# A change to a kernel

A Trainium2 kernel in Tile. Each change is traced through the code before it is run; then its result is given, and at the end why.

## The inputs

From the reference program:

~~~python
D_MODEL = 1024
BATCH = 1
SEQ = 256
DEPTH = 2
CHUNK = 64
N_MIXERS = 2
N_ATTN_LAYERS = (DEPTH + 1) // 2
N_REC_LAYERS = DEPTH // 2
N_HEADS = 16
HEAD_DIM = D_MODEL // N_HEADS
LEFT_CHUNKS = 8
BAND_CHUNKS = LEFT_CHUNKS + 1
BAND = BAND_CHUNKS * CHUNK
MAX_REL_DIST = 128
N_REL = 2 * MAX_REL_DIST + 1
NEG_INF = -1e30
D_RNN = D_MODEL
N_RG_BLOCKS = 8
RG_BLOCK = D_RNN // N_RG_BLOCKS
CONV_WIDTH = 4
RG_C = 8.0
D_FF = 4 * D_MODEL
RMS_EPS = 1e-6
DEPTH_2 = 1
HEAD_DIM_2 = 64
ATTN_WIDTH = D_MODEL // 2
N_ATTN_HEADS = ATTN_WIDTH // HEAD_DIM_2
N_KV_HEADS = 2
KV_WIDTH = N_KV_HEADS * HEAD_DIM_2
WINDOW = 128
BLOCK = 128
ROPE_THETA = 500000.0
ROTARY_DIM = HEAD_DIM_2 // 4
POOL_WINDOWS = (2, 4, 8, 16)
N_POOL_GROUPS = len(POOL_WINDOWS)
POOL_WIDTH = D_MODEL // 2
POOL_GROUP_WIDTH = POOL_WIDTH // N_POOL_GROUPS
MIX_WIDTH = ATTN_WIDTH + POOL_WIDTH
IN_WIDTH = ATTN_WIDTH + 2 * KV_WIDTH + POOL_WIDTH
D_FF_2 = 2816
EPS = 1e-6
_drawn_inputs = setup_inputs
def setup_inputs(seed=0):
    out = dict(first_inputs(seed))
    for name, value in second_inputs(seed + 1).items():
        if name != "x":
            out[name + "_2"] = value
    return out
def setup_inputs(seed=0):
    import zlib
    import numpy as np
    out = dict(_drawn_inputs(seed))
    spreads = {}
    factors = {'rec_b_ga': 28.226,
     'rec_b_gx': 8.0,
     'rec_b_o': 4.418,
     'sink_logits_2': 30.501,
     'ffn2_norm_2': 3.067}
    for name, (base, spread) in spreads.items():
        noise = np.random.default_rng([zlib.crc32(name.encode()), seed]).standard_normal(out[name].shape)
        drawn = base * np.exp(spread * noise) if base else spread * noise
        out[name] = jnp.asarray(drawn.astype(out[name].dtype))
    for name, factor in factors.items():
        out[name] = (out[name] * factor).astype(out[name].dtype)
    return out
~~~

## The kernel

This version passes the check below. Parts that the changes do not touch are left out, as marked.

~~~python
from collections import deque
from contextlib import ExitStack, contextmanager, nullcontext
import concourse.bass as bass
import concourse.tile as tile
from concourse import mybir
from concourse._compat import with_exitstack
from concourse.masks import make_identity
F32 = mybir.dt.float32
F32R = mybir.dt.float32r
AF = mybir.ActivationFunctionType
ALU = mybir.AluOpType
P = 128
T = 256
D = 1024
KD = D // P
EPS = 1e-6
NEG = -1e30
MOST = 3.0e38
NFF = 32
NFF2 = 22
URGENT = 1000
WHOLE = slice(0, 512)
HALVES = slice(0, 256), slice(256, 512)
AHEAD = 3
AFTER = ((3, 4), (4, 6))
TAIL = 5
T_N = (5, 6)
PARKED = {4: 0, 8: 1, 12: 2, 20: 3}
C_BIN, C_CW, C_CB, C_BGA, C_BGX, C_AP, C_PS = 0, 16, 48, 56, 64, 72, 80
N_COL = 84
R_MIX0, R_MLP0, R_MIX1, R_MLP1, R_FIN, R_FFN1, R_MIX2, R_FFN2, R_FIN2, R_BO = range(10)
def flat(ap):
    return ap.rearrange("p t n -> p (t n)")
def blk(x, n):
    return x[:, n * T : (n + 1) * T]
def run(gen):
    for _ in gen:
        pass
def weave(gen, n, side, late=0):
    done = 0
    for i, _ in enumerate(gen):
        upto = min(len(side), max(i + 1 - late, 0) * len(side) // n)
        while done < upto:
            side[done]()
            done += 1
    for f in side[done:]:
        f()
def rest():
    pass
class Core:
    def __init__(self, ctx, tc, a):
        self.tc = tc
        self.nc = nc = tc.nc
        self.a = a
        def pool(name, bufs, **kw):
            return ctx.enter_context(tc.tile_pool(name=name, bufs=bufs, **kw))
        self.const = pool("const", 1)
        self.raw = pool("raw", 4)
# ... lines 59 to 67 left out
        self.ps = pool("ps", 8, space=bass.MemoryType.PSUM)
        self.ident = self.const.tile([P, P], F32, name="ident")
        make_identity(nc, self.ident)
        self.mhalf = self.const.tile([P, 1], F32, name="mhalf")
        nc.vector.memset(self.mhalf, -0.5)
        self.h = [self.const.tile([P, D], F32, name=f"h{t}") for t in range(2)]
        self.plan, self.at, self.loaded, self.fetched = [], {}, 0, 0
        self.high, self.low, self.held, self.hold = {}, {}, deque(), False
        self.side, self.step = deque(), 0
        self.primed, self.home, self.limit, self.gate = [], {}, None, None
    def psum(self, name):
        return self.ps.tile([P, 512], F32, tag="ps", name=name)
    def slot(self, name):
        return self.big.tile([P, 2048], F32, tag="big", name=name)
    def split(self, hi, lo, src):
        high = self.nc.scalar.activation(hi, src, AF.Copy).ins
        return high, self.rest(lo, src, hi)
    def rest(self, lo, src, hi):
        return self.nc.vector.tensor_tensor(
            out=lo, in0=src, in1=hi.bitcast(F32), op=ALU.subtract
        ).ins
    def planned(self, name, src, n=1024):
        for i in range(src.shape[0]):
            self.at[name, i] = len(self.plan)
            self.plan.append((name, i, src[i], n))
    def load(self, upto):
        while self.loaded < min(len(self.plan), upto, self.limit or upto):
            nm, j, src, n = self.plan[self.loaded]
            if (nm, j) in self.high:
                self.loaded += 1
                continue
            self.fetch(self.loaded + 1)
            raw = self.home.pop((nm, j))
            hi = self.wh.tile([P, 1024], F32R, tag="wh", name=f"wh_{nm}_{j}")
            self.nc.scalar.activation(hi[:, :n], raw[:, :n], AF.Copy)
            self.high[nm, j] = hi
            self.held.append((nm, j, n, raw, hi))
            if not self.hold:
                self.lows()
            self.loaded += 1
    def park(self, name, i):
        src = self.plan[self.at[name, i]][2]
        raw = self.raw.tile([P, 1024], F32, tag="raw", name=f"raw_{name}_{i}")
        self.fed = self.nc.sync.dma_start(raw, src).ins
        both = self.big.tile([P, 2048], F32R, tag="big", name=f"wp_{name}_{i}")
        hi, lo = both[:, :1024], both[:, 1024:]
        self.split(hi, lo, raw)
        self.high[name, i], self.low[name, i] = hi, lo
    def fetch(self, upto):
        for i in range(max(self.loaded, self.fetched), upto):
            nm, j, src, n = self.plan[i]
            raw = self.raw.tile([P, 1024], F32, tag="raw", name=f"raw_{nm}_{j}")
            self.fed = self.nc.sync.dma_start(raw[:, :n], src).ins
            self.home[nm, j] = raw
            self.fetched = i + 1
    def lows(self, n=None):
        while self.held and n != 0:
            n = n and n - 1
            nm, j, n, raw, hi = self.held.popleft()
            lo = self.wl.tile([P, 1024], F32R, tag="wl", name=f"wl_{nm}_{j}")
            self.rest(lo[:, :n], raw[:, :n], hi[:, :n])
            self.low[nm, j] = lo
    def weights(self, name, i, low=False):
        self.load(self.at[name, i] + (1 if self.hold else 1 + AHEAD))
        if low and (name, i) not in self.low:
            self.lows()
        return (self.low if low else self.high)[name, i]
    def approach(self, name, i):
        self.end = self.at[name, i] + 1
        while self.end < len(self.plan) and self.plan[self.end][:2] in self.high:
            self.end += 1
        self.fetch(self.end + 2)
        with self.tc.issue_after(self.gate) if self.gate is not None else nullcontext():
            self.load(self.end + 2)
        self.hold, self.gate = True, None
    def nearer(self, n):
        with self.tc.issue_after(self.squared):
            self.load(self.end + n)
    def release(self):
        if self.hold:
            self.hold = False
            with self.behind():
                self.lows()
    @contextmanager
    def behind(self):
        with self.tc.issue_after(self.turned[0]), self.tc.issue_after(self.turned[1]):
            yield
    def urgent(self):
        return self.tc.high_priority(offset=URGENT)
    def first(self, f):
        with self.urgent():
            f()
    def prime(self, func, after=None):
        o = self.sm.tile([P, 1], F32, tag="prime", name=f"prime_{len(self.primed)}")
        self.primed.append(func)
        with self.tc.issue_after(after) if after is not None else nullcontext():
            self.nc.scalar.activation(o, self.mhalf, func)
    def gain(self, row, name):
        t = self.gb.tile([P, D], F32, tag="gb", name=name)
        with self.tc.issue_after(self.fed):
            self.nc.sync.dma_start(t, self.a["rows"][row : row + 1, :].to_broadcast([P, D]))
        return [t[:, n * 512 : (n + 1) * 512] for n in range(2)]
    def spread(self, row, name):
        nc = self.nc
        one = self.const.tile([1, P], F32, name="one")
        nc.vector.memset(one, 1.0)
        t = self.gb.tile([P, D], F32, tag="gb", name=f"row_{name}")
        nc.sync.dma_start(t[0:1, :], self.a["rows"][row : row + 1, :])
        out = []
        for n in range(2):
            out.append(self.psum(f"{name}_{n}"))
            nc.tensor.matmul(out[n], one, t[0:1, n * 512 : (n + 1) * 512], start=True, stop=True)
        return out
    def b_gen(self, xt, blocks, evac, fill=0, mid=(), late=(3, 4), whole=None):
        nc = self.nc
        def high(ps, chunk, fb, j, t=None):
            hi = self.weights(chunk[0], 2 * chunk[1] + j).rearrange("p (k n) -> p k n", n=256)
            for kk in range(4):
                k = 4 * j + kk
                if t is None:
                    o, x = ps, xt[:, k].rearrange("p t s n -> p (t s n)")
                else:
                    o, x = ps[:, t * T : (t + 1) * T], xt[:, k, t].rearrange("p s n -> p (s n)")
                nc.tensor.matmul(
                    o, hi[:, kk, fb * P : (fb + 1) * P], x, start=k == 0 and t != 1, stop=False
                )
        def low(ps, chunk, fb, j):
            lo = self.weights(chunk[0], 2 * chunk[1] + j, True).rearrange("p (k n) -> p k n", n=256)
            o = ps.rearrange("p (t s n) -> p t s n", t=2, s=2)[:, :, 0, :]
            for kk in range(4):
                k = 4 * j + kk
                nc.tensor.matmul(
                    o, lo[:, kk, fb * P : (fb + 1) * P], xt[:, k, :, 0, :], start=False, stop=k == KD - 1
                )
        def summed(ps, chunk, fb, j):
            hi, lo = (
                self.weights(chunk[0], 2 * chunk[1] + j, low).rearrange("p (k n) -> p k n", n=256)
                for low in (False, True)
            )
            for kk in range(4):
                k = 4 * j + kk
                for w, part in ((hi, 0), (hi, 1), (lo, 0)):
                    nc.tensor.matmul(
                        ps, w[:, kk, fb * P : (fb + 1) * P], xt[:, k, :, part, :],
                        start=k == 0 and w is hi and not part, stop=k == KD - 1 and w is lo,
                    )
        def done(chunk, fb, ps):
            evac(chunk[0], chunk[2] + fb, ps.rearrange("p (t s n) -> p t s n", t=2, s=2))
        mid = list(mid)
        first = [(c, fb) for c in blocks[:fill] for fb in range(2)]
        acc = []
        for i, (c, fb) in enumerate(first):
# ... lines 220 to 233 left out
        for i, ((c, fb), ps) in enumerate(zip(first, acc)):
# ... lines 235 to 266 left out
    def join(self, out, ps, name, bias=None, scale=1.0):
        nc = self.nc
        tb = self.tmp.tile([P, 2, P], F32, tag="tb", name=f"tb_{name}")
        if bias is None:
            nc.scalar.activation(tb, ps[:, :, 1, :], AF.Copy, scale=scale)
        else:
            nc.scalar.activation(tb, ps[:, :, 1, :], AF.Identity, bias=bias)
        if scale == 1.0:
            nc.vector.tensor_tensor(out=out, in0=ps[:, :, 0, :], in1=tb, op=ALU.add)
        else:
            nc.vector.scalar_tensor_tensor(
                out=out, in0=ps[:, :, 0, :], scalar=scale, in1=tb, op0=ALU.mult, op1=ALU.add
            )
    def stationary(self, name, src):
        parts = {}
        def chunk(i):
            if i not in parts:
                hl = [
                    self.lhs.tile([P, 512], F32R, tag=f"l{s}", name=f"l{s}_{name}_{i}") for s in range(2)
                ]
                with self.urgent():
                    self.split(hl[0], hl[1], src(i))
                parts[i] = hl
            return parts[i]
        def lhs(k, t, s):
            return chunk(k // 2)[s][:, (k % 2) * T + t * P : (k % 2) * T + (t + 1) * P]
        return lhs
    def a_gen(self, name, nk, lhs, evac, head=0, mid=(), tail=4, hook=(), late=0, half=False):
        nc = self.nc
        acc = {}
        def bank(t, n):
            if (t, n) not in acc:
                acc[t, n] = self.psum(f"a_{name}_{t}{n}")
            return acc[t, n]
        def high(k, t, n, part):
            w = self.weights(name, k)[:, n * 512 : (n + 1) * 512]
            nc.tensor.matmul(bank(t, n), lhs(k, t, part), w, start=k == 0 and not part, stop=False)
        def low(k, t, n):
            w = self.weights(name, k, True)[:, n * 512 : (n + 1) * 512]
            nc.tensor.matmul(bank(t, n), lhs(k, t, 0), w, start=False, stop=k == nk - 1)
        def mm(k, t, n):
            high(k, t, n, 0)
            high(k, t, n, 1)
            low(k, t, n)
        mid, hook = list(mid), list(hook)
        for t in range(2 if head else 0):
            for k in range(head):
                for part in range(2):
                    for n in range(2):
                        high(k, t, n, part)
                for n in range(2 if k else 0):
                    low(k - 1, t, n)
                if t == 0 and k >= head - 2 and mid:
                    mid.pop(0)()
                yield
            for n in range(2):
                low(head - 1, t, n)
        for f in mid:
            f()
        for k in range(head, nk - tail):
            for t in range(2):
                for n in range(2):
                    mm(k, t, n)
                yield
        normed = bool(hook)
        if normed:
            self.approach(name, nk - 1)
        for t in range(2):
            for n in range(2):
                for i, k in enumerate(range(nk - tail, nk)):
                    mm(k, t, n)
                    if t == 1 and n == 1 and i >= late and hook:
                        hook.pop(0)()
                        if not hook:
                            with self.urgent(), self.behind():
                                evac(1, 0, bank(1, 0), WHOLE)
                    if k == nk - 1 and not (hook and t and not n):
                        with self.urgent():
                            for cc in HALVES if half and t and n else (WHOLE,):
                                evac(t, n, bank(t, n)[:, cc], cc)
                        if normed:
                            self.nearer(AFTER[t][n])
                    yield
    def later(self, delay, f):
        self.side.append((self.step + delay, f))
    def stepped(self, gen):
        for _ in gen:
            self.step += 1
            while self.side and self.side[0][0] <= self.step:
                self.side.popleft()[1]()
            yield
    def flush(self):
        while self.side:
            self.side.popleft()[1]()
class Norm:
    def __init__(self, c, row, name, scale=None, spread=False):
        self.c, self.name, self.scale = c, name, scale
        self.g = (c.spread if spread else c.gain)(row, f"g_{name}")
        self.sums, self.hn = {}, {}
        self.x = None
    def evac(self, t, n, ps, cc=WHOLE):
        c, nc = self.c, self.c.nc
        h = self.part(c.h[t], n, cc)
        if self.scale is None:
            nc.vector.tensor_tensor(out=h, in0=ps, in1=h, op=ALU.add)
        else:
            nc.vector.scalar_tensor_tensor(
                out=h, in0=ps, scalar=self.scale, in1=h, op0=ALU.mult, op1=ALU.add
            )
        self.stat(t, n, cc)
        if n == 1 and cc.stop == 512:
            self.finish(t)
    def part(self, x, n, cc=WHOLE):
        return x[:, n * 512 + cc.start : n * 512 + cc.stop]
    def token(self, t):
        if t not in self.hn:
            self.hn[t] = self.c.tok.tile([P, D], F32, tag="hn", name=f"hn_{self.name}{t}")
        return self.hn[t]
    def stat(self, t, n, cc=WHOLE):
        self.square(t, self.part(self.c.h[t], n, cc), self.part(self.token(t), n, cc))
    def square(self, t, x, junk, i=0):
        c = self.c
        parts = self.sums.setdefault((t, i), [])
        ss = c.sm.tile([P, 1], F32, tag=f"ss{i}", name=f"ss{i}_{self.name}{t}_{len(parts)}", bufs=6)
        c.squared = c.nc.scalar.activation(
            junk, x, AF.Square, scale=1.0 / 32.0, accum_out=ss
        ).ins
        parts.append(ss)
    def sum(self, t, i=0, least=EPS):
        c = self.c
        parts = self.sums.pop((t, i))
        v = c.sm.tile([P, 1], F32, tag=f"v{i}", name=f"v{i}_{self.name}{t}")
        c.nc.vector.scalar_tensor_tensor(
            out=v, in0=parts[0], scalar=least, in1=parts[1], op0=ALU.add, op1=ALU.add
        )
        for ss in parts[2:]:
            c.nc.vector.tensor_tensor(out=v, in0=v, in1=ss, op=ALU.add)
        return v
    def power(self, v, name):
        r = self.c.sm.tile([P, 1], F32, tag="r", name=f"r_{name}")
        self.c.nc.gpsimd.tensor_tensor(out=r, in0=v, in1=self.c.mhalf, op=ALU.pow)
        return r
    def finish(self, t):
        r = self.power(self.sum(t), f"{self.name}{t}")
        for n in range(2):
            self.c.nc.vector.scalar_tensor_tensor(
                out=self.part(self.hn[t], n), in0=self.part(self.c.h[t], n), scalar=r, in1=self.g[n],
                op0=ALU.mult, op1=ALU.mult,
            )
    def turned(self, t):
        def half(n):
            c = self.c
            if self.x is None:
                self.x = c.xt.tile([P, KD, 2, 2, P], F32R, tag="xt", name=f"xt_{self.name}")
            ps = c.psum(f"tr_{self.name}{t}_{n}")
            for i in range(4):
                c.nc.tensor.transpose(
                    ps[:, i * P : (i + 1) * P], self.hn[t][:, n * 512 + i * P : n * 512 + (i + 1) * P],
                    c.ident,
                )
            k = slice(4 * n, 4 * n + 4)
            with c.urgent():
                c.turned = c.split(
                    self.x[:, k, t, 0, :], self.x[:, k, t, 1, :], ps.rearrange("p (k n) -> p k n", n=P)
                )
        return [lambda: half(0), lambda: half(1)]
class Norm2(Norm):
    def __init__(self, c, row, row2, name):
        super().__init__(c, row, name)
        self.g2 = c.gain(row2, f"g2_{name}")
        self.r = {}
    def evac(self, t, n, ps, cc=WHOLE):
        c, nc = self.c, self.c.nc
        h, hn = (self.part(x, n, cc) for x in (c.h[t], self.token(t)))
        nc.vector.tensor_tensor(out=hn, in0=ps, in1=h, op=ALU.add)
        nc.vector.tensor_tensor(out=h, in0=hn, in1=self.g[n][:, cc], op=ALU.mult)
        for i, src in enumerate((hn, h)):
            junk = c.tmp.tile([P, 512], F32, tag="s", name=f"junk{i}_{self.name}{t}{n}{cc.start}", bufs=4)
            self.square(t, src, junk[:, cc], i)
        if n == 1 and cc.stop == 512:
            self.finish(t)
    def finish(self, t):
        c, nc = self.c, self.c.nc
        v, u = self.sum(t), self.sum(t, 1, 0.0)
        w = c.sm.tile([P, 1], F32, tag="w", name=f"w_{self.name}{t}")
        nc.vector.scalar_tensor_tensor(out=w, in0=v, scalar=EPS, in1=u, op0=ALU.mult, op1=ALU.add)
        r12 = self.power(w, f"{self.name}{t}_2")
        self.r[t] = self.power(v, f"{self.name}{t}")
        for n in range(2):
            nc.vector.scalar_tensor_tensor(
                out=self.part(self.hn[t], n), in0=self.part(c.h[t], n), scalar=r12, in1=self.g2[n],
                op0=ALU.mult, op1=ALU.mult,
            )
    def turned(self, t):
        first, second = super().turned(t)
        def after():
            second()
            with self.c.behind():
                for u in range(2):
                    self.c.nc.scalar.activation(self.c.h[u], self.c.h[u], AF.Copy, scale=self.r[u])
        return [first, after if t else second]
class Last(Norm):
    def __init__(self, c, row, name, out, scale):
        super().__init__(c, row, name, scale)
        self.out = out
    def stat(self, t, n, cc=WHOLE):
        c, nc = self.c, self.c.nc
        h = self.part(c.h[t], n, cc)
        junk = c.tmp.tile([P, 512], F32, tag="s", name=f"junk_{self.name}{t}{n}{cc.start}", bufs=4)
        if t and n and cc.start:
            parts = self.sums[t, 0]
            ss = c.sm.tile([P, 1], F32, tag="ss0", name=f"ss0_{self.name}_last", bufs=6)
# ... lines 479 to 487 left out
    def gained(self, t, n):
        self.c.nc.vector.tensor_tensor(
            out=self.part(self.token(t), n), in0=self.part(self.c.h[t], n), in1=self.g[n], op=ALU.mult
        )
    def finish(self, t):
        nc = self.c.nc
        r = self.power(self.sum(t), f"{self.name}{t}")
        if t:
            self.gained(t, 1)
        for n in (1, 0):
            hn = self.part(self.hn[t], n)
            if n:
                nc.vector.tensor_scalar_mul(hn, hn, r)
            else:
                nc.scalar.activation(hn, hn, AF.Copy, scale=r)
            nc.sync.dma_start(self.out[0, t * P : (t + 1) * P, n * 512 : (n + 1) * 512], hn)
@with_exitstack
def forward(ctx: ExitStack, tc, a, out):
    nc = tc.nc
    c = Core(ctx, tc, a)
    ctx.enter_context(tc.manual_schedule(engines={mybir.EngineType.PE}))
    def fetch(t):
        for n in range(2):
            cc = slice(n * 512, (n + 1) * 512)
            nc.sync.dma_start(c.h[t][:, cc], a["x"][0, t * P : (t + 1) * P, cc])
    norm = Norm(c, R_MIX0, "mix0", spread=True)
    fetch(0)
    c.planned("v", a["w_v"])
    with c.urgent():
        for n in range(2):
            norm.stat(0, n)
        norm.finish(0)
    c.hold = True
    c.load(1)
    for i, f in enumerate(norm.turned(0)):
        f()
        with c.behind():
            if not i:
                c.lows()
            else:
                c.hold = False
            c.load(2 + i)
            if not i:
                fetch(1)
    with c.urgent(), c.behind():
        for n in range(2):
            norm.stat(1, n)
# ... lines 535 to 539 left out
    def mlp_plan(i):
        c.planned(f"m{i}", a["w_m1"][i])
        c.planned(f"n{i}", a["w_m2"][i])
    def ffn_plan(i):
        for j in range(NFF2 // 2):
            c.planned(f"g{i}_{j}", a[f"w_g{i}"][2 * j : 2 * j + 2])
            c.planned(f"u{i}_{j}", a[f"w_u{i}"][2 * j : 2 * j + 2])
        c.planned(f"d{i}", a[f"w_d{i}"])
# ... lines 548 to 552 left out
    for half in range(2):
        c.planned(f"i{half}", a["w_qkv2"][4 * half : 4 * half + 4], 768)
        c.planned(f"p{half}", a["w_pc"][2 * half : 2 * half + 2])
    c.planned("mo", a["w_mo"])
    ffn_plan(2)
    cols = c.const.tile([P, N_COL], F32, name="cols")
    norm = attention(c, norm, cols)
    norm = mlp(c, 0, norm, lambda: Norm(c, R_MIX1, "mix1"))
    norm = recurrent(c, norm, cols)
    norm = mlp(c, 1, norm, lambda: Norm2(c, R_FIN, R_FFN1, "ffn1"))
    norm = ffn(c, 1, norm, lambda: Norm(c, R_MIX2, "mix2", 0.5))
    norm = mixer(c, norm, cols)
    ffn(c, 2, norm, lambda: Last(c, R_FIN2, "fin2", out, 0.5))
def attention(c, norm, cols):
    nc, a = c.nc, c.a
    xt = norm.x
    vt = c.slot("vt")
    def evac_v(t, n, ps, cc):
        nc.scalar.activation(vt[:, t * D + n * 512 : t * D + (n + 1) * 512], ps, AF.Copy)
    run(c.a_gen(
        "v", KD, lambda k, t, s: xt[:, k, t, s, :], evac_v, head=5, mid=norm.turned(1), tail=3,
    ))
    qt, kt, ot = c.slot("qt"), c.slot("kt"), c.slot("ot")
    bias = [c.slot(f"bias{i}") for i in range(2)]
    for i in range(2):
        nc.sync.dma_start(bias[i], a["bias"][i])
        nc.gpsimd.memset(bias[i].rearrange("p (h u) -> p h u", u=T)[0:64, :, 192:256], NEG)
    def evac(name, f, ps):
        dst = blk(qt if name[0] == "q" else kt, f)
        with c.urgent():
            c.join(
                dst.rearrange("p (t n) -> p t n", n=P), ps, f"{name}_{f}",
                scale=0.125 if name[0] == "q" else 1.0,
            )
    state = {}
    def scores(f):
        ps = [c.psum(f"s_{f}_{e}") for e in range(2)]
        for t in (1, 0):
            for e in range(2):
                p0 = e * 64
                q, k = blk(qt, f)[p0 : p0 + 64, :], blk(kt, f)[p0 : p0 + 64, :]
                nc.tensor.matmul(
                    ps[e][:, t * 128 : t * 256 + 128], q[:, t * 128 : (t + 1) * 128],
                    k[:, 0 : (t + 1) * 128], start=True, stop=True,
                )
        for e in range(2):
            hd = 2 * f + e
            b = blk(bias[hd // 8], hd % 8)
            s = c.tmp.tile([P, 512], F32, tag="s", name=f"sc_{hd}", bufs=4)
            nm, sums, rc = (c.sm.tile([P, 2], F32, tag=f"a{i}", name=f"a{i}_{hd}") for i in range(3))
            parts = ((0, slice(0, 128), b[:, 128:256]), (1, slice(128, 384), b))
            for t, cc, bb in parts:
                nc.vector.tensor_tensor_reduce(
                    out=s[:, cc], in0=ps[e][:, cc], in1=bb, scale=-1.0, scalar=MOST,
                    op0=ALU.add, op1=ALU.min, accum_out=nm[:, t : t + 1],
                )
            for t, cc, bb in parts:
                nc.scalar.activation(
                    s[:, cc], s[:, cc], AF.Exp, bias=nm[:, t : t + 1], scale=-1.0,
                    accum_out=sums[:, t : t + 1],
                )
            nc.vector.reciprocal(out=rc, in_=sums)
            for t, cc, bb in parts:
                nc.vector.tensor_scalar_mul(s[:, cc], s[:, cc], rc[:, t : t + 1])
            state["s", hd] = s
    def turn(hd):
        s = state.pop(("s", hd))
        pp = c.psum(f"pt_{hd}")
        for i in range(3):
            cc = slice(i * P, (i + 1) * P)
            nc.tensor.transpose(pp[:, cc], s[:, cc], c.ident)
        pt = c.tmp.tile([P, 512], F32, tag="pt", name=f"pts_{hd}", bufs=2)
        c.last = c.gate = nc.scalar.activation(pt[:, 0:384], pp[:, 0:384], AF.Copy).ins
        state["pt", hd] = pt
    def apply(f):
        oc = c.psum(f"o_{f}")
        for t in range(2):
            for e in range(2):
                hd = 2 * f + e
                pt = state["pt", hd]
                nc.tensor.matmul(
                    oc[e * 64 : (e + 1) * 64, t * 128 : 256], vt[:, t * D + hd * 64 : t * D + (hd + 1) * 64],
                    pt[:, t * 256 : t * 128 + 256], start=t == 0, stop=t == 1,
                )
        nc.scalar.activation(blk(ot, f), oc[:, 0:256], AF.Copy)
    def pairs(first, last):
        side = []
        for i in range(first, last):
            if i < 8:
                side.append(lambda i=i: scores(i))
            else:
                side.append(rest)
            if 0 <= i - 2 < 8:
                side.append(lambda i=i: apply(i - 2))
            if 0 <= i - 1 < 8:
                side.append(lambda i=i: turn(2 * i - 2))
                side.append(lambda i=i: turn(2 * i - 1))
        return [lambda f=f: c.first(f) for f in side]
    for j in range(4):
        gen = c.b_gen(xt, [(f"q{j}", 0, 2 * j), (f"k{j}", 0, 2 * j)], evac)
        weave(gen, 8, pairs(2 * j - 2, 2 * j) if j else [], late=1)
        if not j:
            nc.sync.dma_start(cols, a["cols"])
            decay(c, cols)
    norm = Norm(c, R_MLP0, "mlp0")
    gen = c.a_gen(
        "ao", KD, c.stationary("ao", lambda i: ot[:, i * 512 : (i + 1) * 512]), norm.evac,
        hook=norm.turned(0),
    )
    weave(gen, 7, pairs(6, 10))
    return norm
def mlp(c, layer, norm, following):
    nc = c.nc
    z = [c.slot(f"z{layer}_{i}") for i in range(NFF // 8)]
    c.prime((AF.Sigmoid, AF.Silu)[layer], c.last)
    def evac(name, f, ps):
        s = c.tmp.tile([P, 2, P], F32, tag="e0", name=f"s_m{layer}_{f}")
        c.join(s, ps, f"m{layer}_{f}")
        nc.vector.scalar_tensor_tensor(
            out=blk(z[f // 8], f % 8), in0=flat(s), scalar=0.0, in1=flat(s), op0=ALU.max, op1=ALU.mult
        )
    blocks = [(f"m{layer}", i, 2 * i) for i in range(NFF // 2)]
    run(c.b_gen(norm.x, blocks, evac, fill=3, mid=norm.turned(1)))
    norm = following()
    lhs = c.stationary(f"n{layer}", lambda i: z[i // 4][:, (i % 4) * 512 : (i % 4 + 1) * 512])
    gen = c.a_gen(f"n{layer}", NFF, lhs, norm.evac, hook=norm.turned(0), late=1 if layer else 0, tail=T_N[layer])
    for step, _ in enumerate(gen):
        if not layer and step % 2 and step // 2 in PARKED:
            c.park("r", PARKED[step // 2])
    return norm
def decay(c, cols):
    nc = c.nc
    p = cols[:, C_AP : C_AP + 8]
    ab, e, z, z2, poly, coef = (c.const.tile([P, 8], F32, name=f"sp{i}") for i in range(6))
    nc.scalar.activation(ab, p, AF.Abs)
    nc.scalar.activation(e, ab, AF.Exp, scale=-1.0)
    nc.vector.tensor_scalar_add(z, e, 2.0)
    nc.vector.reciprocal(out=z, in_=z)
    nc.vector.tensor_tensor(out=z, in0=z, in1=e, op=ALU.mult)
    nc.vector.tensor_tensor(out=z2, in0=z, in1=z, op=ALU.mult)
    nc.vector.memset(poly, 1.0 / 19.0)
    for n in range(17, 0, -2):
        nc.vector.tensor_tensor(out=poly, in0=poly, in1=z2, op=ALU.mult)
        nc.vector.tensor_scalar_add(poly, poly, 1.0 / n)
    nc.vector.tensor_tensor(out=poly, in0=poly, in1=z, op=ALU.mult)
    nc.vector.tensor_scalar(out=ab, in0=p, scalar1=-1.0, scalar2=0.0, op0=ALU.mult, op1=ALU.max)
    nc.vector.scalar_tensor_tensor(out=poly, in0=poly, scalar=2.0, in1=ab, op0=ALU.mult, op1=ALU.add)
    nc.vector.tensor_scalar_mul(coef, poly, -8.0)
    nc.vector.tensor_scalar_mul(e, poly, -4.0)
    c.coef, c.halved = coef, e
def recurrent(c, norm, cols):
# ... lines 704 to 706 left out
    bo = c.gain(R_BO, "b_o")
    last = {}
    def col(i, n):
        return cols[:, i + n : i + n + 1]
    def act(out, in_, func, after=None, **kw):
        if after is None:
            last[func] = nc.scalar.activation(out, in_, func, **kw).ins
        else:
            with c.tc.issue_after(last[after]):
                last[func] = nc.scalar.activation(out, in_, func, **kw).ins
    def gates(n):
        for i, (dst, cb) in enumerate(((rr, C_BGA), (ig, C_BGX))):
            gp = c.psum(f"g{i}_{n}")
            w = gw[:, (i * 8 + n) * P : (i * 8 + n + 1) * P]
            nc.tensor.matmul(gp[:, 0:T], w, blk(xc, n), start=True, stop=True)
            act(blk(dst, n), gp[:, 0:T], AF.Sigmoid, bias=col(cb, n))
        act(blk(th, n), blk(rr, n), AF.Tanh, scale=c.halved[:, n : n + 1])
        nc.gpsimd.tensor_tensor(out=blk(ig, n), in0=blk(ig, n), in1=blk(xc, n), op=ALU.mult)
        if n == 7:
            scans()
    def scans():
        for n in range(4):
            q = slice(n * 512, (n + 1) * 512)
            act(th[:, q], th[:, q], AF.Sqrt, after=AF.Tanh, scale=-1.0)
            nc.vector.tensor_tensor(out=ig[:, q], in0=ig[:, q], in1=th[:, q], op=ALU.mult)
        for n in range(8):
            act(blk(rr, n), blk(rr, n), AF.Exp, after=AF.Sqrt, scale=c.coef[:, n : n + 1])
            if n % 2:
                q = slice((n - 1) * T, (n + 1) * T)
# ... lines 736 to 740 left out
    def evac(name, n, ps):
        if n >= 8:
            nc.scalar.activation(blk(yy, n - 8), ps, AF.Identity, bias=col(C_BIN, n))
            return
        xp = c.tmp.tile([P, 3 + T], F32, tag="e0", name=f"xp_{n}")
        nc.gpsimd.memset(xp[:, 0:3], 0.0)
        if n >= 6:
            nc.scalar.activation(xp[:, 3:], ps, AF.Identity, bias=col(C_BIN, n))
        else:
            c.join(xp[:, 3:].rearrange("p (t n) -> p t n", n=P), ps, f"x{n}", bias=col(C_BIN, n))
        x = blk(xc, n)
        nc.scalar.activation(x, xp[:, 0:T], AF.Identity, scale=col(C_CW, n), bias=col(C_CB, n))
        for tap in range(1, 4):
            nc.vector.scalar_tensor_tensor(
                out=x, in0=xp[:, tap : tap + T], scalar=col(C_CW + 8 * tap, n), in1=x,
                op0=ALU.mult, op1=ALU.add,
            )
        c.later((8, 8, 8, 8, 6, 6, 3, 3)[n], lambda: c.first(lambda: gates(n)))
# ... lines 759 to 775 left out
def ffn(c, which, norm, following):
# ... lines 777 to 779 left out
    def evac(name, f, ps):
        s = c.tmp.tile([P, 2, P], F32, tag="e0", name=f"s_{name}_{f}")
        c.join(s, ps, f"{name}_{f}")
        if name[0] == "g":
            gates[f] = c.tmp.tile([P, 512], F32, tag="pt", name=f"sg_{name}_{f}", bufs=2)[:, 0:T]
            c.last = nc.scalar.activation(gates[f], flat(s), AF.Silu).ins
        else:
            nc.vector.tensor_tensor(
                out=blk(z[f // 8], f % 8), in0=flat(s), in1=gates.pop(f), op=ALU.mult
            )
    blocks = [(f"{gu}{which}_{i}", 0, 2 * i) for i in range(NFF2 // 2) for gu in "gu"]
    run(c.b_gen(norm.x, blocks, evac, fill=3, mid=norm.turned(1), late=(4, 4) if which == 1 else (3, 4)))
    norm = following()
    if which == 1:
        c.prime(AF.Exp, c.last)
    lhs = c.stationary(f"d{which}", lambda i: z[i // 4][:, (i % 4) * 512 : (i % 4 + 1) * 512])
    hook = [] if isinstance(norm, Last) else norm.turned(0)
    run(c.a_gen(f"d{which}", NFF2, lhs, norm.evac, hook=hook, tail=TAIL if hook else 4, half=not hook))
    return norm
def mixer(c, norm, cols):
    nc, a = c.nc, c.a
    xt = norm.x
    rope = c.const.tile([P, 2, 2, 16], F32, name="rope")
    nc.sync.dma_start(rope, a["rope"])
    sink = c.const.tile([P, 8], F32, name="sink")
    nc.sync.dma_start(sink, a["sink"][0:1, :].to_broadcast([P, 8]))
    less = c.const.tile([P, 8], F32, name="less")
    with c.tc.issue_after(c.squared):
        nc.vector.tensor_scalar_mul(less, sink, -1.0)
    pm, pools, mix, ro, rot = (c.slot(f"mix{i}") for i in range(5))
    nc.sync.dma_start(pm, a["pm"])
    nc.sync.dma_start(pools[:, 1024:1536], a["pw"])
    pt, pw = pools[:, 0:1024], pools[:, 1024:1536]
    qr, kr, vt = ro[:, 0:1024], ro[:, 1024:1280], ro[:, 1280:1536]
    mask = pools[:, 1536:2048].rearrange("p (t n) -> p t n", n=T)
# ... lines 815 to 823 left out
    acc = {}
    def qkv(k, t, low=None, ns=(0, 1)):
        for n in ns:
            cc = slice(512 * n, 512 + 256 * n)
            if (t, n) not in acc:
                acc[t, n] = c.psum(f"qk_{t}{n}")
            product(acc[t, n][:, : cc.stop - cc.start], k, t, (f"i{k // 4}", k % 4, cc), low)
    def pooled(k, t, low=None):
        if (t, 2) not in acc:
            acc[t, 2] = c.psum(f"pc_{t}")
        cc = slice((k % 2) * 512, (k % 2 + 1) * 512)
        product(acc[t, 2], k, t, (f"p{k // 4}", k % 4 // 2, cc), low)
    def product(o, k, t, piece, low):
        name, i, cc = piece
        if not low:
            hi = c.weights(name, i)[:, cc]
            nc.tensor.matmul(o, xt[:, k, t, 0, :], hi, start=k == 0, stop=False)
            nc.tensor.matmul(o, xt[:, k, t, 1, :], hi, start=False, stop=False)
        if low is not False:
            lo = c.weights(name, i, True)[:, cc]
            nc.tensor.matmul(o, xt[:, k, t, 0, :], lo, start=False, stop=k == KD - 1)
    def rotate(t):
        qk = acc[t, 0], acc[t, 1]
        tq = rot[:, t * 640 : (t + 1) * 640].rearrange("p (h d) -> p h d", d=64)
        nc.scalar.activation(
            tq[:, 0:8, :].rearrange("p (j g) d -> p g j d", g=2),
            qk[0].rearrange("p (g j d) -> p g j d", g=2, d=64), AF.Copy, scale=0.125,
        )
        c.rotated = nc.scalar.activation(flat(tq[:, 8:10, :]), qk[1][:, 0:128], AF.Copy).ins
        nc.vector.tensor_copy(vt[:, t * P : (t + 1) * P], qk[1][:, 128:256])
        cos = rope[:, t, 0:1, :].to_broadcast([P, 10, 16])
        sa = c.tmp.tile([P, 10, 16], F32, tag="ra", name=f"ra_{t}", bufs=1)
        sb = c.tmp.tile([P, 10, 16], F32, tag="rb", name=f"rb_{t}", bufs=1)
        nc.vector.tensor_tensor(out=sa, in0=tq[:, :, 0:16], in1=cos, op=ALU.mult)
        for o, i in ((0, 8), (8, 0)):
            nc.vector.tensor_tensor(
                out=sb[:, :, o : o + 8], in0=tq[:, :, i : i + 8],
                in1=rope[:, t, 1:2, o : o + 8].to_broadcast([P, 10, 8]), op=ALU.mult,
            )
        nc.vector.tensor_tensor(out=tq[:, :, 0:16], in0=sa, in1=sb, op=ALU.add)
        return tq
    def turn_qk(t, tq):
        ps, pk = c.psum(f"qt2_{t}"), c.psum(f"kt2_{t}")
        nc.tensor.transpose(pk[:, 0:P], flat(tq[:, 8:10, :]), c.ident)
        for j in range(4):
            nc.tensor.transpose(
                ps[:, j * P : (j + 1) * P], flat(tq[:, 2 * j : 2 * j + 2, :]), c.ident
            )
        nc.vector.tensor_copy(kr[:, t * P : (t + 1) * P], pk[:, 0:P])
        return nc.vector.tensor_copy(
            qr.rearrange("p (j s) -> p j s", s=T)[:, :, t * P : (t + 1) * P],
            ps.rearrange("p (j n) -> p j n", n=P),
        ).ins
    mid = norm.turned(1)
    for t in range(2):
        for k in range(4):
            qkv(k, t, False)
        for k in range(4):
            pooled(k, t, False)
            if t == 0 and k < 2:
                mid.pop(0)()
    c.release()
    for t in range(2):
        for k in range(4):
            qkv(k, t, True)
            pooled(k, t, True)
    c.limit = c.at["mo", 0]
    tq, turned = [], []
    for t in range(2):
        for n in range(2):
            for k in range(4, 8):
                qkv(k, t, ns=(n,))
        with c.urgent():
            tq.append(rotate(t))
    c.load(c.limit)
    c.fetch(c.limit + 4)
    for t in range(2):
        with c.urgent():
            turned.append(turn_qk(t, tq[t]))
        for k in range(4, 8):
            pooled(k, t)
        with c.urgent():
            nc.scalar.activation(pt[:, t * 512 : (t + 1) * 512], acc[t, 2], AF.Copy)
    c.limit, c.hold = None, True
    with c.tc.issue_after(c.rotated):
        c.load(c.at["mo", 0] + 4)
    c.hold = False
    with c.tc.issue_after(turned[1]):
        c.lows(2)
    def pool_gen():
        dd = {}
        def mean(g):
            ps = c.psum(f"pd_{g}")
            for t, out, start, stop in (
                (1, slice(120, T), True, False), (0, slice(120, 136), False, True), (0, slice(0, 120), True, True),
            ):
                nc.tensor.matmul(
                    ps[:, out], pt[:, t * 512 + g * P : t * 512 + (g + 1) * P],
                    blk(pm, g * 2 + t)[:, out], start=start, stop=stop,
                )
            dd[g] = c.tmp.tile([P, T], F32, tag="e0", name=f"pdd_{g}")
            with c.urgent():
                nc.vector.tensor_copy(dd[g], ps[:, 0:T])
        def mixed(g):
            py = c.psum(f"py_{g}")
            nc.tensor.matmul(py[:, 0:T], pw[:, g * P : (g + 1) * P], dd.pop(g), start=True, stop=True)
            nc.scalar.activation(
                blk(mix, 4 + g), py[:, 0:T], AF.Copy, scale=cols[:, C_PS + g : C_PS + g + 1]
            )
        for g in range(5):
            if g < 4:
                mean(g)
            if g:
                mixed(g - 1)
            yield
    state = {}
    def scores(j):
        ps = [c.psum(f"s2_{j}_{e}") for e in range(2)]
        for t in range(2):
            for e in range(2):
                q, k = blk(qr, j)[e * 64 : (e + 1) * 64, :], kr[e * 64 : (e + 1) * 64, :]
                nc.tensor.matmul(
                    ps[e][:, t * T : (t + 1) * T], q[:, t * P : (t + 1) * P], k, start=True, stop=True
                )
        for e in range(2):
            hd = j + 4 * e
            s = c.tmp.tile([P, 2, T], F32, tag="s", name=f"s2s_{hd}", bufs=4)
            nm, sums, es, rc = (
                c.sm.tile([P, 2], F32, tag=f"a{i}", name=f"m{i}_{hd}") for i in range(4)
            )
            for t in range(2):
                nc.vector.tensor_tensor_reduce(
                    out=s[:, t, :], in0=ps[e][:, t * T : (t + 1) * T], in1=mask[:, t, :], scale=-1.0,
                    scalar=less[:, hd : hd + 1], op0=ALU.add, op1=ALU.min, accum_out=nm[:, t : t + 1],
                )
            for t in range(2):
                nc.scalar.activation(
                    s[:, t, :], s[:, t, :], AF.Exp, bias=nm[:, t : t + 1], scale=-1.0,
                    accum_out=sums[:, t : t + 1],
                )
            nc.scalar.activation(es, nm, AF.Exp, bias=sink[:, hd : hd + 1])
            nc.vector.tensor_tensor(out=rc, in0=sums, in1=es, op=ALU.add)
            nc.vector.reciprocal(out=rc, in_=rc)
            for t in range(2):
                nc.vector.tensor_scalar_mul(s[:, t, :], s[:, t, :], rc[:, t : t + 1])
            state["s", hd] = s
    def turn(hd):
        s = state.pop(("s", hd))
        pp = c.psum(f"p2_{hd}")
        for kt in range(2):
            for t in range(2):
                nc.tensor.transpose(
                    pp[:, (2 * kt + t) * P : (2 * kt + t + 1) * P], s[:, t, kt * P : (kt + 1) * P], c.ident
                )
        pts = c.tmp.tile([P, 2, T], F32, tag="pt", name=f"pt2_{hd}", bufs=2)
        c.last = c.gate = nc.scalar.activation(pts, pp.rearrange("p (t n) -> p t n", n=T), AF.Copy).ins
        state["pt", hd] = pts
    def apply(j):
        oc = c.psum(f"o2_{j}")
        for kt in range(2):
            for e in range(2):
                nc.tensor.matmul(
                    oc[e * 64 : (e + 1) * 64, 0:T], vt[:, kt * P + e * 64 : kt * P + (e + 1) * 64],
                    state["pt", j + 4 * e][:, kt, :], start=kt == 0, stop=kt == 1,
                )
        nc.scalar.activation(blk(mix, j), oc[:, 0:T], AF.Copy)
    c.first(lambda: scores(0))
    c.lows()
    side = [lambda: scores(1), rest, rest, rest, rest, rest]
    for i in range(4):
        side += [lambda i=i: turn(i), lambda i=i: turn(i + 4)]
        side += [lambda i=i: scores(i + 2)] if i < 2 else [rest]
        side += [lambda i=i: apply(i)]
    norm = Norm(c, R_FFN2, "ffn2")
    lhs = c.stationary("mo", lambda i: mix[:, (i + 2) % 4 * 512 : ((i + 2) % 4 + 1) * 512])
    def both():
        yield from pool_gen()
        yield from c.a_gen("mo", KD, lhs, norm.evac, hook=norm.turned(0))
    weave(both(), 12, [lambda f=f: c.first(f) for f in side])
    c.prime(AF.Silu, c.last)
    return norm
def pool_matrix():
    import numpy as np
    m = np.zeros((4, T, T), np.float32)
    for gi, w in enumerate((2, 4, 8, 16)):
        half = w // 2
        for t in range(T):
            for lo, hi in ((t - half, t + half - 1), (t - half + 1, t + half)):
                lo, hi = max(lo, 0), min(hi + 1, T)
                m[gi, lo:hi, t] += np.float32(0.5) / np.float32(hi - lo)
            m[gi, t, t] -= 1
    return m
def rope_tables():
    import numpy as np
    f = np.float32
    inv = f(500000.0) ** (-np.arange(0, 16, 2, dtype=f) / f(16))
    ang = np.arange(T, dtype=f)[:, None] * inv.astype(f)[None, :]
    cos, sin = np.cos(ang).astype(f), np.sin(ang).astype(f)
    both = np.stack([np.concatenate([cos, cos], 1), np.concatenate([-sin, sin], 1)], 1)
    return both.reshape(2, P, 2, 16).transpose(1, 0, 2, 3)
def toeplitz(rel):
    import numpy as np
    b = np.concatenate([np.repeat(rel[:, 256:257], 127, axis=1), rel[:, :0:-1]], axis=1)
    w = np.lib.stride_tricks.sliding_window_view(b, T, axis=1)[:, ::-1]
    return w.reshape(2, 8, P, T).transpose(0, 2, 1, 3).reshape(2, P, 2048)
def laid_out(i):
    import numpy as np
    def stationary(w):
        f = w.shape[1]
        v = w.reshape(2, 4, P, f // 256, 256).transpose(3, 0, 2, 1, 4)
        return v.reshape(f // 128, P, 1024)
    def moving(w):
        return w.reshape(-1, P, w.shape[1])
    def feat(v):
        return v.reshape(-1, P).T
# ... lines 1039 to 1042 left out
    out = {
        "x": i["x"],
        "rows": np.concatenate([
            i["norm_mix"][0:1], i["norm_mlp"][0:1], i["norm_mix"][1:2], i["norm_mlp"][1:2],
            i["norm_final"][None], i["ffn1_norm_2"], i["mix_norm_2"], i["ffn2_norm_2"],
            i["final_norm_2"][None], i["rec_b_o"],
        ]),
        "cols": np.concatenate(
            [feat(i["rec_b_in"][0])]
            + [feat(i["rec_conv_w"][0, j]) for j in range(4)]
            + [feat(i["rec_conv_b"][0]), i["rec_b_ga"][0].T, i["rec_b_gx"][0].T]
            + [feat(i["rec_a_param"][0]), feat(i["pool_scale_2"][0])], axis=1,
        ),
        "bias": toeplitz(i["attn_rel_bias"][0]),
        "w_qk": stationary(qkv[:, :2048]),
        "w_v": moving(qkv[:, 2048:]),
# ... lines 1059 to 1069 left out
        ])),
        "sink": i["sink_logits_2"],
        "pw": i["pool_w_2"][0].transpose(1, 0, 2).reshape(P, 512),
        "pm": pool_matrix().reshape(4, 2, P, T).transpose(2, 0, 1, 3).reshape(P, 2048),
# ... lines 1074 to 1080 left out
def kernel(**inputs):
    import numpy as np
    import concourse.bacc as bacc
    from concourse.bass_utils import run_bass_kernel_spmd
    nc = bacc.Bacc("TRN2", target_bir_lowering=False, num_devices=1)
    arrays, aps = {}, {}
    for name, v in laid_out({k: np.asarray(v) for k, v in inputs.items()}).items():
        arrays[f"in_{name}_dram"] = v
        aps[name] = nc.dram_tensor(
            f"in_{name}_dram", v.shape, mybir.dt.from_np(v.dtype), kind="ExternalInput"
        ).ap()
    out = nc.dram_tensor("out_0_dram", (1, T, D), F32, kind="ExternalOutput").ap()
# ... lines 1093 to 1097 left out
~~~

## The check

Each version is built for the chip and then run in the instruction-level simulator with its race detector on. The run must end, and the outputs must be finite and agree with the reference within bounds. A version can fail by a data race, a semaphore race, a deadlock, NaN or inf, wrong values, a read of memory that it has not written, or a refusal by the build. The simulator fills memory that was never written with NaN and refuses most reads of bytes that still belong to an earlier tile. Tile gives a tile its slot at its first write; tiles of one tag take their slots in the order in which the code first writes them, while other ready work may be reordered; a deadlock over slots is found when the kernel is built.

## Change 1, to the kernel above

~~~diff
--- before.py
+++ after.py
@@ -36,10 +36,10 @@
 def run(gen):
     for _ in gen:
         pass
-def weave(gen, n, side, late=0):
+def weave(gen, n, side):
     done = 0
     for i, _ in enumerate(gen):
-        upto = min(len(side), max(i + 1 - late, 0) * len(side) // n)
+        upto = min(len(side), (i + 1) * len(side) // n)
         while done < upto:
             side[done]()
             done += 1
@@ -120,17 +120,16 @@
             self.fed = self.nc.sync.dma_start(raw[:, :n], src).ins
             self.home[nm, j] = raw
             self.fetched = i + 1
-    def lows(self, n=None):
-        while self.held and n != 0:
-            n = n and n - 1
+    def lows(self, most=None):
+        for _ in range(len(self.held) if most is None else min(most, len(self.held))):
             nm, j, n, raw, hi = self.held.popleft()
             lo = self.wl.tile([P, 1024], F32R, tag="wl", name=f"wl_{nm}_{j}")
             self.rest(lo[:, :n], raw[:, :n], hi[:, :n])
             self.low[nm, j] = lo
     def weights(self, name, i, low=False):
         self.load(self.at[name, i] + (1 if self.hold else 1 + AHEAD))
-        if low and (name, i) not in self.low:
-            self.lows()
+        while low and (name, i) not in self.low:
+            self.lows(1)
         return (self.low if low else self.high)[name, i]
     def approach(self, name, i):
         self.end = self.at[name, i] + 1
@@ -579,11 +578,9 @@
         nc.gpsimd.memset(bias[i].rearrange("p (h u) -> p h u", u=T)[0:64, :, 192:256], NEG)
     def evac(name, f, ps):
         dst = blk(qt if name[0] == "q" else kt, f)
-        with c.urgent():
-            c.join(
-                dst.rearrange("p (t n) -> p t n", n=P), ps, f"{name}_{f}",
-                scale=0.125 if name[0] == "q" else 1.0,
-            )
+        c.join(
+            dst.rearrange("p (t n) -> p t n", n=P), ps, f"{name}_{f}", scale=0.125 if name[0] == "q" else 1.0
+        )
     state = {}
     def scores(f):
         ps = [c.psum(f"s_{f}_{e}") for e in range(2)]
@@ -622,7 +619,7 @@
             cc = slice(i * P, (i + 1) * P)
             nc.tensor.transpose(pp[:, cc], s[:, cc], c.ident)
         pt = c.tmp.tile([P, 512], F32, tag="pt", name=f"pts_{hd}", bufs=2)
-        c.last = c.gate = nc.scalar.activation(pt[:, 0:384], pp[:, 0:384], AF.Copy).ins
+        c.last = nc.scalar.activation(pt[:, 0:384], pp[:, 0:384], AF.Copy).ins
         state["pt", hd] = pt
     def apply(f):
         oc = c.psum(f"o_{f}")
@@ -650,7 +647,7 @@
         return [lambda f=f: c.first(f) for f in side]
     for j in range(4):
         gen = c.b_gen(xt, [(f"q{j}", 0, 2 * j), (f"k{j}", 0, 2 * j)], evac)
-        weave(gen, 8, pairs(2 * j - 2, 2 * j) if j else [], late=1)
+        weave(gen, 8, pairs(2 * j - 2, 2 * j) if j else [])
         if not j:
             nc.sync.dma_start(cols, a["cols"])
             decay(c, cols)
@@ -860,7 +857,7 @@
                 out=sb[:, :, o : o + 8], in0=tq[:, :, i : i + 8],
                 in1=rope[:, t, 1:2, o : o + 8].to_broadcast([P, 10, 8]), op=ALU.mult,
             )
-        nc.vector.tensor_tensor(out=tq[:, :, 0:16], in0=sa, in1=sb, op=ALU.add)
+        c.spun = nc.vector.tensor_tensor(out=tq[:, :, 0:16], in0=sa, in1=sb, op=ALU.add).ins
         return tq
     def turn_qk(t, tq):
         ps, pk = c.psum(f"qt2_{t}"), c.psum(f"kt2_{t}")
@@ -907,7 +904,8 @@
     c.limit, c.hold = None, True
     with c.tc.issue_after(c.rotated):
         c.load(c.at["mo", 0] + 4)
-    c.hold = False
+    with c.tc.issue_after(c.spun):
+        c.lows(1)
     with c.tc.issue_after(turned[1]):
         c.lows(2)
     def pool_gen():
@@ -927,9 +925,10 @@
         def mixed(g):
             py = c.psum(f"py_{g}")
             nc.tensor.matmul(py[:, 0:T], pw[:, g * P : (g + 1) * P], dd.pop(g), start=True, stop=True)
-            nc.scalar.activation(
-                blk(mix, 4 + g), py[:, 0:T], AF.Copy, scale=cols[:, C_PS + g : C_PS + g + 1]
-            )
+            with c.urgent():
+                nc.scalar.activation(
+                    blk(mix, 4 + g), py[:, 0:T], AF.Copy, scale=cols[:, C_PS + g : C_PS + g + 1]
+                )
         for g in range(5):
             if g < 4:
                 mean(g)
@@ -961,7 +960,7 @@
                     s[:, t, :], s[:, t, :], AF.Exp, bias=nm[:, t : t + 1], scale=-1.0,
                     accum_out=sums[:, t : t + 1],
                 )
-            nc.scalar.activation(es, nm, AF.Exp, bias=sink[:, hd : hd + 1])
+            c.weighed = nc.scalar.activation(es, nm, AF.Exp, bias=sink[:, hd : hd + 1]).ins
             nc.vector.tensor_tensor(out=rc, in0=sums, in1=es, op=ALU.add)
             nc.vector.reciprocal(out=rc, in_=rc)
             for t in range(2):
@@ -988,18 +987,35 @@
                 )
         nc.scalar.activation(blk(mix, j), oc[:, 0:T], AF.Copy)
     c.first(lambda: scores(0))
-    c.lows()
-    side = [lambda: scores(1), rest, rest, rest, rest, rest]
-    for i in range(4):
-        side += [lambda i=i: turn(i), lambda i=i: turn(i + 4)]
-        side += [lambda i=i: scores(i + 2)] if i < 2 else [rest]
-        side += [lambda i=i: apply(i)]
+    at = c.at["mo", 0]
+    def more(n):
+        c.fetch(at + n)
+        with c.tc.issue_after(c.weighed):
+            c.load(at + n)
+    first = c.first
+    after = (
+        lambda: first(lambda: scores(1)),
+        rest,
+        rest,
+        lambda: first(lambda: turn(0)),
+        lambda: more(5),
+        lambda: (first(lambda: turn(4)), c.lows(1)),
+        lambda: (first(lambda: (scores(2), apply(0))), more(6)),
+        lambda: first(lambda: turn(1)),
+        lambda: (first(lambda: (turn(5), scores(3))), more(7)),
+        lambda: (first(lambda: (apply(1), turn(2))), c.lows(1)),
+        lambda: (first(lambda: turn(6)), more(8)),
+        lambda: (first(lambda: (apply(2), turn(3))), c.lows(1)),
+        lambda: (first(lambda: (turn(7), apply(3))), c.lows()),
+    )
     norm = Norm(c, R_FFN2, "ffn2")
     lhs = c.stationary("mo", lambda i: mix[:, (i + 2) % 4 * 512 : ((i + 2) % 4 + 1) * 512])
     def both():
         yield from pool_gen()
         yield from c.a_gen("mo", KD, lhs, norm.evac, hook=norm.turned(0))
-    weave(both(), 12, [lambda f=f: c.first(f) for f in side])
+    for i, _ in enumerate(both()):
+        if i < len(after):
+            after[i]()
     c.prime(AF.Silu, c.last)
     return norm
 def pool_matrix():
~~~

### Trace

1. The hunks in order.
   - `weave` loses `late`; pacing only.
   - `lows` now takes `most`. `weights` pops lows one at a time until the wanted one exists (tags `wl`, `raw`).
   - Attention `evac` loses `urgent`.
   - Attention `turn` no longer sets `c.gate`.
   - The `b_gen` weave starts its side work one step earlier.
   - `rotate` records `c.spun`.
   - After `c.load(c.at["mo", 0] + 4)`, the line `c.hold = False` is replaced by `c.lows(1)` behind `c.spun`.
   - `mixed` becomes urgent.
   - `scores` in the mixer records `c.weighed`.
   - The mixer's `c.lows()` and woven `side` are replaced by the 13-entry tuple `after`, with `more(n)` doing fetch and load (tags `raw`, `wh`, `wl`, `ps`, `s`, `pt`).

2. Can the new `while low and ...: self.lows(1)` spin with `held` empty? Every `load` that makes a `high` also does `self.held.append(...)`, and `park` writes `self.low` directly. A loaded piece is therefore in `held` or in `low`, and each trip pops one. The loop ends.

3. Attention weave. With `len(side)` side calls over 8 steps, j=1 runs `pairs(0, 2)`: scores(0), scores(1), turn(0), turn(1). scores(0) and scores(1) read blocks 0 and 1 of `qt`/`kt`, which were written while j=0 was traced and flushed. j=3 runs `pairs(4, 6)`, reading blocks 4 and 5 from j=2. No read is traced ahead of its write. Dropping `urgent` around `join` changes priority only, because the data edges remain.

4. `c.gate` is unset in attention. `approach` handles this with `if self.gate is not None else nullcontext()`. The mixer still sets it in its own `turn`, so only an ordering preference is lost.

5. The new names. `c.spun` is written by `rotate(1)` before `c.lows(1)` uses it. `c.weighed` is written by `scores(0)` before the first `more`. Each is an instruction on the engine of the work behind it: VectorE for `rest`, ScalarE for the high copies.

6. The steps of `both()`. `pool_gen` gives steps 0-4. `a_gen("mo")`, with nk=8 and tail=4, gives k=0..3 by t at steps 5-12, and the tail starts at 13. Is `mix` written before it is split?
   - Chunk 0 at step 5 reads blocks 4 and 5 from mixed(0) and mixed(1), traced by step 2.
   - Chunk 1 at step 9 reads blocks 6 and 7, traced by step 4.
   - Chunks 2 and 3 first appear in the tail. apply(0..3) are traced at steps 6, 9, 11 and 12. All are earlier.

7. Slots of `s` (4) and `pt` (2).
   - scores(0) and scores(1) fill the four `s`. scores(2) at step 6 reuses those of heads 0 and 4, read by turn(0) at 3 and turn(4) at 5. scores(3) at step 8 follows turn(1) at 7 and turn(5) at 8.
   - turn(1) at step 7 reuses the `pt` read by apply(0) at 6. turn(2) follows apply(1) inside step 9, turn(3) follows apply(2) at 11, and turn(7) takes the slot of head 6, also read by apply(2).
   - In these pools every reader precedes the reuser on the PE.

8. `raw` (4 slots, `pool("raw", 4)`) through the mo weights.
   - mo0..3 take the four slots. `lows(1)` and `lows(2)` retire mo0, mo1, mo2.
   - Step 4 fetches mo4 (mo0's slot). Step 5 lowers mo3. Step 6 fetches mo5, step 8 mo6, step 10 mo7 (mo3's slot).
   - Step 9 lowers mo4, step 11 mo5, step 12 mo6 and mo7.
   - At the end of step 12 `held` is empty. mo3's low exists before k=3 at step 11.

9. What does `hold` equal after that? `c.limit, c.hold = None, True` set it, and the removed `c.hold = False` was the only line that cleared it before `both()`. `weights`, `load`, `lows`, `fetch` and `a_gen` never clear it; of the printed methods only `release` does. So `hold` is True when `a_gen` calls `self.approach("mo", 7)`.

10. Effect inside `approach`. `self.load(self.end + 2)` runs before `self.hold, self.gate = True, None`. Before the change `hold` was False there, so `if not self.hold: self.lows()` lowered mo7, g2_0 piece 0 and g2_0 piece 1 at once. Now those two ffn pieces (call them E0, E1) stay in `held`.
    - `nearer(3)` at t=0,n=0 adds E2.
    - `nearer(4)` at t=0,n=1 adds E3.
    - The t=1,n=0 call is skipped, because `hook` is still full.
    - `nearer(6)` at the end adds E4 and E5.
    - That makes six held pieces. Formerly it was four, E2..E5, which exactly filled `raw`.

11. Six raws in four slots. E0..E3 occupy all four. E4's `dma_start` needs E0's slot, and that slot frees only after E0's last accessor, `self.rest(lo, raw, hi)`, which is now deferred. `a_gen` asks for no E low, so E0's low waits for `release`, or for a low request in `b_gen`. `release` issues it `with self.behind()`, that is after `self.turned[1]`, the VectorE half of the latest transposition.

12. Does anything before that transposition need E4? The ffn runs `b_gen(norm.x, blocks, evac, fill=3, mid=norm.turned(1), late=(3, 4))`. Its blocks are g2_0, u2_0, g2_1, so `first` has six items, and items 4 and 5 read g2_1, which is E4 and E5. `mid` holds the two transposition halves of token 1, and `late=(3, 4)` places the second at item 4. The loop body and its call of `release` are left out, so whether the second half follows or precedes item 4's matmuls is not visible.

13. Suppose it follows, as in `a_gen` and the mixer, where `mid.pop(0)()` comes after the matmuls of its step.
    - PE order is fixed by `manual_schedule`: matmul on E4, then the second transposition.
    - The matmul waits for E4's high copy, which waits for E4's raw.
    - That raw waits for E0's low, which waits behind `turned`.
    - `turned` waits for the transposition queued after the matmul on the PE. The Trainium skill's TensorE page says matmuls start and complete in program order, so the transposition cannot pass it.
    - The cycle closes, and the build's scheduler would find it.

    If the transposition precedes item 4, E0's low can run in time and no cycle forms.

14. Could another printed line lower E0 earlier? The final `c.lows()` of `after` runs at step 12, before `approach` loads E0. `nearer` only loads. `c.prime(AF.Silu, c.last)` touches no weights. None does.

15. Other places. For `wl`, mo4's low at step 9 follows mo0's last reader at step 6, and mo6/mo7 at step 12 follow the readers of mo2 and mo3; its slot count is left out, but no reader there depends on the later low. The urgent `mixed` keeps its edges from `py` and to `mix`. No operand changes memory or engine, so no new hardware rule is met.

16. Weighing. Data order, the `s` and `pt` pools and the mo weights hold up. The one fault found is the lost `c.hold = False`: six deferred lows against four `raw` slots, with the first low tied behind a transposition that probably sits after the matmul needing the fifth piece. It rests partly on the unprinted body of `b_gen`, though `late=(3, 4)` and the printed pattern of popping `mid` after the matmuls point to the cycle. The forecast is a slot deadlock found at build, with a pass as the alternative if the transposition comes first.

Verdict before the run: it deadlocks (chance of passing: 36 in 100).

### Result

The version deadlocked.

~~~text
DeadlockException: Deadlock detected!
Tile raw_g2_1_0_8181 (needed by I-8182, InstDMACopy from kernel.py::120) is waiting for a slot of tag 'raw' of pool 'raw' (bufs=4); all of that tag's slots are held by raw_g2_0_0_8068, raw_g2_0_1_8070, raw_u2_0_0_8100, raw_u2_0_1_8125.
If the tiles on a line above must be live at the same time, raise bufs= for their tag or give some of them another tag.
  line 1109, in kernel: with tile.TileContext(nc) as tc:
~~~

## Trying a fix

Steps 9 to 13 found it. The waiting tile raw_g2_1_0 is their E4, and the four holders, g2_0_0, g2_0_1, u2_0_0 and u2_0_1, are E0 to E3, which fill tag 'raw' (bufs=4). The repair must clear `hold` after the last `more` and before `approach`.

~~~diff
--- before.py
+++ after.py
@@ -1007,5 +1007,5 @@
         lambda: (first(lambda: turn(6)), more(8)),
         lambda: (first(lambda: (apply(2), turn(3))), c.lows(1)),
-        lambda: (first(lambda: (turn(7), apply(3))), c.lows()),
+        lambda: (first(lambda: (turn(7), apply(3))), c.release()),
     )
     norm = Norm(c, R_FFN2, "ffn2")
~~~

At step 12 `release` clears `hold` and lowers mo6 and mo7 behind a mixer transposition already queued. `approach` then lowers g2_0's two pieces as it loads them, so only four pieces stay held, and g2_1's copies reuse the raw slots of g2_0. The paced loads up to step 10 keep `hold` set. The risk is that the lows of g2_0 are traced before the tail's readers of mo, with the count of `wl` unprinted; the passing version had that order too. Chance of passing: 90 in 100.

The patched version passed the check.

The pass confirms that clearing `hold` in the last entry of `after` is enough; the patched version was not run on a chip. The patch cures the fault for the check. It keeps the paced loads and lows and gives up no part of the change. `release` also puts the lows of mo6 and mo7 behind an older transposition, an edge that the cure does not need. No other printed place needs mending, and no hunk was tested alone. The word "must" before the patch is too strict: the run shows that this place works, not that it is the only one, and a low that frees a slot of `raw` in time would also break the wait.

## Why change 1 failed

The rule comes from the code and the message: pieces held for a later low may not exceed the slots of their raw tag, unless a low that frees one can run before the next piece is needed. Before the change `c.hold = False` protected these lines, because `approach` then lowered the pieces that it loaded at once. Which edge closes the cycle rests on left-out lines of `b_gen`; the message does not name it.

On a chip. The build stops while the instructions are being ordered, so no program exists and nothing reaches a chip.

The trace in hindsight. Steps 9 to 11 decided the case and hold. Steps 12 and 13 rested on left-out lines of `b_gen`: the position of the second transposition against the `g2_1` matmuls was a guess. The deadlock settles that something closes the cycle, but not that it is this PE edge. The slot and `mix` checks of steps 6 to 8 fit the patched version, which keeps their order. No second fault showed.

To carry over. When a change drops the line that clears a deferral flag, count the pieces held back at the next prefetch against the slots of their tag, and find which instruction frees the first slot and what that instruction waits for.
